# A change to a kernel

A Trainium2 kernel in raw Bass. Each change is traced through the code before it is run; then its result is given, and at the end why.

## The inputs

From the reference program:

~~~python
D_MODEL = 1024
BATCH = 1
SEQ = 512
DEPTH = 2
CHUNK = 64
N_MIXERS = 4
Q_BLOCK = 128
EPS = 1e-6
SUBLN_EPS = 1e-5
NEG = -1e30
N_BUCKETS = 32
MAX_DISTANCE = 128
N_ATT_HEADS = 8
DA_HEADS = N_ATT_HEADS
DA_DIM = D_MODEL // (2 * DA_HEADS)
DA_VDIM = 2 * DA_DIM
CONV_WIDTH = 31
SA_HEADS = N_ATT_HEADS
SA_DIM = D_MODEL // SA_HEADS
SA_LATENT = 256
IDX_HEADS = 8
IDX_DIM = 64
TOPK_MAX = 256
SA_QBLOCK = 64
SA_IN = D_MODEL + SA_LATENT + IDX_HEADS * IDX_DIM + IDX_DIM + IDX_HEADS
SG_CHUNK = 128
SG_WIDTH = 2 * D_MODEL
SG_GROUPS = 8
FFN_DIM = 2816
FFN_CONV = 3
kernel_name = "hybrid_streaming_interleaved_trunk"
~~~

The reference program's inputs, by name, type and shape:

~~~text
x: float32 [1, 512, 1024]
c: float32 [1, 1024]
rel_table: float32 [32, 8]
ada_w: float32 [2, 1024, 6144]
ada_b: float32 [2, 6144]
norm_g: float32 [2, 2, 1024]
final_g: float32 [1024]
da_w_in: float32 [1, 1024, 3072]
da_lam: float32 [1, 4, 64]
da_subln_g: float32 [1, 128]
da_w_out: float32 [1, 1024, 1024]
cv_w_pw1: float32 [1, 1024, 2048]
cv_b_pw1: float32 [1, 2048]
cv_w_dw: float32 [1, 31, 1024]
cv_b_dw: float32 [1, 1024]
cv_ln_g: float32 [1, 1024]
cv_ln_b: float32 [1, 1024]
cv_w_pw2: float32 [1, 1024, 1024]
cv_b_pw2: float32 [1, 1024]
sa_w_in: float32 [0, 1024, 1864]
sa_kv_g: float32 [0, 256]
sa_w_uk: float32 [0, 256, 8, 128]
sa_w_uv: float32 [0, 256, 8, 128]
sa_w_out: float32 [0, 1024, 1024]
sg_w_in: float32 [0, 1024, 4096]
sg_b_in: float32 [0, 4096]
sg_ln_g: float32 [0, 2048]
sg_ln_b: float32 [0, 2048]
sg_w_s: float32 [0, 8, 128, 128]
sg_b_s: float32 [0, 8, 128]
sg_w_out: float32 [0, 2048, 1024]
sg_b_out: float32 [0, 1024]
ff_w_up: float32 [2, 1024, 5632]
ff_w_dw: float32 [2, 3, 5632]
ff_b_dw: float32 [2, 5632]
ff_w_down: float32 [2, 2816, 1024]
~~~

## The kernel

This version passes the check below. Parts that the changes do not touch are left out, as marked.

~~~python
from contextlib import ExitStack
from math import exp
import numpy as np
import concourse.bass as bass
from concourse import mybir
F32 = mybir.dt.float32
F32R = mybir.dt.float32r
ALU = mybir.AluOpType
ACT = mybir.ActivationFunctionType
P = 128
D = 1024
S = 512
DK = D // P
HEADS = 8
# ... lines 15 to 24 left out
NEG = -1e30
HUGE = 3e38
KEYS_BACK = S - 1
RELS = KEYS_BACK + P
RELS_PAD = 640
DOWN_K = (8, 7, 7)
TRI = (0, 1, 3, 6, 10)
COPIES = 16
PARAMS = {}
PARAM_COLS = 0
for _name, _n in (("c", DK), ("ada_b", 96), ("norm_g", 32), ("final_g", DK), ("subln_g", 1),
                  ("b_pw1", 16), ("b_dw", 8), ("ln_g", 8), ("ln_b", 8), ("b_pw2", 8),
                  ("w_dw", 8 * TAPS), ("ff", 2 * FM * 8)):
    PARAMS[_name] = PARAM_COLS
    PARAM_COLS += _n
class Phase:
    def __init__(self, group, tile, per_group, groups):
        self.group, self.tile, self.per_group, self.groups = group, tile, per_group, groups
        self.bodies = groups // 2
    def chunks(self, j):
        return DOWN_K[j] if self in (DOWN0, DOWN1) else DK
    def after(self, per_group, groups):
        return Phase(self.group + self.groups, self.tile + self.per_group * self.groups, per_group, groups)
HEAD = Phase(0, 0, 3, HEADS)
OUT = HEAD.after(2, DK // 2)
UP0 = OUT.after(2, FM)
DOWN0 = UP0.after(3, DK)
PW1 = DOWN0.after(2, DK)
PW2 = PW1.after(2, DK // 2)
UP1 = PW2.after(2, FM)
DOWN1 = UP1.after(3, DK)
HEAD_FROM_2 = Phase(2, 6, 3, HEADS - 2)
PW1_FROM_2 = Phase(PW1.group + 2, PW1.tile + 4, 2, DK - 2)
LN_EXP_SET = 6
LATE_ORDER, LATE_FREE = (2, 4, 1, 3), (1, 2, 3, 4, 4, 4, 5, 5)
POOL_FINAL, FINAL_ORDER = 2, (2, 3, 0, 4, 5, 6, 1, 7)
LATE0 = 4 + 8 * HEADS
SQ_ORDER = (4, 5, 0, 1, 2, 3, 6, 7)
EARLY = 4
FIRST_AT = (0, DK, DK // 2, DK + DK // 2)
MID = 5
LATE = 7
MID_CH, LATE_CH = 12, 12 + MID
SHIFT = (0, 24, 48, 72)
# ... lines 69 to 79 stand in the diff
    def __init__(self):
        self.start, self.step, self.i, self.n = 0, 0, 0, 0
    def body(self, i):
        self.i, self.n = i, 0
    def loop(self, step):
        self.start, self.n, self.step = self.start + self.n, 0, step
    def tick(self):
        self.n += 1
        return 1
    def now(self, back=0):
        v = self.start + self.n - back
        return v + self.i * self.step if self.step else v
    def end_loop(self, bodies):
        assert self.n == self.step, (self.n, self.step)
        self.start += bodies * self.step
        self.step, self.i, self.n = 0, 0, 0
def trunk(nc, w_tiles, ada_w, params, x_in, consts, table, lam, scratch, out):
    with ExitStack() as ctx:
        cursor = [(nc.sbuf_base + 63) // 64 * 64]
        def at(name, shape, dtype, offset):
            return nc.alloc_sbuf_tensor_at(name, shape, dtype, offset=offset)
        offset_of = {}
        def sb(name, shape, dtype=F32):
            t = at(name, shape, dtype, cursor[0])
            offset_of[name] = cursor[0]
            cursor[0] += (4 * int(np.prod(shape[1:])) + 63) // 64 * 64
            return t
        def sem(name):
            return ctx.enter_context(nc.semaphore(name))
        x = sb("x", [P, DK, S])
        prm = sb("prm", [P, PARAM_COLS])
        mod = sb("mod", [P, 96])
        gain = sb("gain", [P, 4, DK])
        small = sb("small", [P, 64])
        cact = sb("cact", [P, DK])
        gated_bias = sb("gated_bias", [P, DK])
        ident = sb("ident", [P, P])
        ones = sb("ones", [P, P])
        ones_r = sb("ones_r", [P, P], F32R)
        big = cursor[0]
        a_hi = sb("a_hi", [P, FM, S], F32R)
        a_lo = sb("a_lo", [P, FM, S], F32R)
        end = cursor[0]
        w_raw = sb("w_raw", [P, 2, DK, P])
# ... lines 124 to 126 left out
        h_hi = sb("h_hi", [P, DK, S], F32R)
        h_lo = sb("h_lo", [P, DK, S], F32R)
# ... lines 129 to 146 left out
        bias = sb("bias", [P, HEADS, S])
# ... lines 148 to 170 left out
        homes_of_pieces += [offset_of[t] + piece_bytes * (2 + n) for t in ("h_hi", "h_lo") for n in range(2)]
# ... lines 172 to 178 left out
        acc_even = at("acc_even", [P, 3, S], F32, offset_of["h_lo"])
# ... lines 180 to 186 left out
        sig = sb("sig", [P, S])
# ... lines 188 to 192 left out
        psum = ctx.enter_context(nc.psum_tensor("psum", [P, 8, S], F32))
# ... lines 194 to 199 left out
        SUM_AT, SQ_AT = 0, 1
        DELTA_AT, RSTD_AT, SILU_AT = 4, 5, 6
        LAST_OUT = HEAD_OUT = 2
# ... lines 203 to 223 left out
        h_hi_ready = sem("h_hi_ready")
# ... lines 225 to 231 left out
        sig_ready, prod_ready = sem("sig_ready"), sem("prod_ready")
# ... lines 233 to 235 left out
        used = sem("used")
        ada_mm = sem("ada_mm")
# ... lines 238 to 244 left out
        sc_read = sem("sc_read")
# ... lines 246 to 250 left out
        u_ready, y_ready = sem("u_ready"), sem("y_ready")
# ... lines 252 to 254 left out
        def col(name, n=0):
            if isinstance(n, int):
                return prm[:, PARAMS[name] + n:PARAMS[name] + n + 1]
            return prm[:, bass.ds(n + PARAMS[name], 1)]
        def mcol(n):
            return mod[:, n:n + 1] if isinstance(n, int) else mod[:, bass.ds(n, 1)]
        def tile_of(t, n):
            return t[:, n, :] if isinstance(n, int) else t[:, bass.ds(n, 1), :].rearrange("p o s -> p (o s)")
        def f(t):
            return t.bitcast(F32)
        def lin(i, base, step):
            return base + step * i if isinstance(i, int) else i * step + base
        def piece(t, n):
            return t[n] if isinstance(n, int) else t[bass.ds(n, 1)].rearrange("o p n -> p (o n)")
# ... lines 269 to 273 left out
        def slot_of(ph, i, l):
            pg = ph.per_group
            if ph is OUT and isinstance(i, int) and i == 1 and l < 2:
# ... lines 277 to 297 left out
        def _(sp):
            sp.dma_start(prm[:], params).then_inc(params_in, 16)
            def load_tile(ph, i, l):
                pg = ph.per_group
                if not (isinstance(i, int) and ph.tile + 2 * pg * i + l < 2):
# ... lines 303 to 326 left out
            for lo in range(step):
                sp.dma_start(bias[lo:P:step],
# ... lines 329 to 334 left out
            def load_ada(it, c, n):
                if not (isinstance(it, int) and it == 0 and c == 0 and n < 2):
# ... lines 337 to 374 left out
            sp.wait_ge(used, DOWN0.group)
# ... lines 376 to 380 left out
            for l in range(4):
                load_tile(PW1, 0, l)
                for q in ((0, 1), (2, 3), (), ())[l]:
                    load_late(DOWN0.bodies - 1, q)
            with sp.Fori(1, PW1.bodies) as i:
                for l in range(4):
                    load_tile(PW1, i, l)
# ... lines 388 to 399 left out
        def _(pool):
            nc.gpsimd.memset(ones[:], 1.0).then_inc(ones_ready, 1)
# ... lines 402 to 407 left out
            def conv_part(i, c):
                pool.wait_ge(prod_ready, lin(i, POOL_TAPS * c + 2, 2 * POOL_TAPS))
                pool.wait_ge(y_ready, lin(i, c + 1, 2))
                b = POOL_TAPS * c
                nc.gpsimd.tensor_tensor(acc_p[:, c], prod[:, b % PRODS], prod[:, (b + 1) % PRODS],
                                        ALU.add).then_inc(pool_conv, 2)
                for n in range(2, pool_taps_of(2 * i + c) if isinstance(i, int) else POOL_TAPS):
                    pool.wait_ge(prod_ready, lin(i, b + n + 1, 2 * POOL_TAPS))
                    pool.wait_ge(pool_conv, lin(i, b + n, 2 * POOL_TAPS))
                    nc.gpsimd.tensor_tensor(acc_p[:, c], acc_p[:, c], prod[:, (b + n) % PRODS],
                                            ALU.add).then_inc(pool_conv, 1)
            def bias_copy(g, par):
                nc.gpsimd.tensor_copy(tmps[par][:], tile_of(bias, g)).then_inc(bias_ready, 1)
            def mask_add(h):
                nc.gpsimd.tensor_tensor(bias[:, h, S - P:S], bias[:, h, S - P:S], mask, ALU.add)\
# ... lines 423 to 447 left out
            for l in range(4):
                lo_tile(PW1, 0, l)
            with pool.Fori(0, PW1.bodies - 1) as i:
# ... lines 451 to 456 left out
            for c in range(2):
                conv_part(PW1.bodies - 1, c)
# ... lines 459 to 475 left out
        def _(act):
# ... lines 477 to 486 left out
            def slots_free(ph, i, c):
                act.wait_ge(used, lin(i, ph.group + c - 1, 2))
            def split_group(ph, i, c):
                slots_free(ph, i, c)
                for j in range(ph.per_group):
                    split_tile(ph, i, ph.per_group * c + j)
# ... lines 493 to 496 left out
            def load_table(function):
                if function == ACT.Ln:
                    load_ln_exp()
                else:
                    nc.scalar.activation(sm(TABLE), ones[:, 0:1], function)
            def inverse_rms(n):
                act.wait_ge(sq_added, DK * (n + 1))
                nc.scalar.activation(rms[:], psum[:, OB], ACT.Ln, bias=sm(EPS6), scale=1.0 / D).then_inc(log_ready, 1)
# ... lines 505 to 520 left out
            nc.scalar.activation(rms[:], psum[:, OB], ACT.Ln, bias=sm(EPS6), scale=1.0 / D).then_inc(log_ready, 1)
# ... lines 522 to 524 left out
            def hi_of_h(n, m):
                act.wait_ge(t_ready, 8 * n + m + 1)
                nc.scalar.activation(h_hi[:, m], turn(n, m), ACT.Identity,
                                     bias=mod[:, SHIFT[n] + m:SHIFT[n] + m + 1]).then_inc(h_hi_ready, 1)
# ... lines 529 to 549 left out
            nc.scalar.activation(ones_r[:], ones[:], ACT.Copy).then_inc(ones_rounded, 1)
# ... lines 551 to 567 left out
            def copy_v(it, c):
                act.wait_ge(used, lin(it, c + 1, 2))
                nc.scalar.activation(v_t[:], psum[:, 2], ACT.Copy).then_inc(v_copied, 1)
            def o_high(m):
                act.wait_ge(o_normed, m + 2)
                nc.scalar.activation(h_hi[:, m], o_t[:, m], ACT.Copy).then_inc(h_hi_ready, 1)
            def attend_act(it, c, splits, next_qk, highs=False):
                def exp_of(i, mp):
# ... lines 576 to 579 left out
                    nc.scalar.activation(to, z_of(i, mp), ACT.Exp, bias=sm(NM + 2 * i + mp), scale=-1.0,
# ... lines 581 to 631 left out
                for m in range(EARLY if isinstance(it, int) and c == 0 else 0):
                    o_high(m)
                act.wait_ge(ms_done, lin(it, c + 1, 2))
                nc.scalar.activation(o_sq[:], psum[:, OB], ACT.Ln, bias=sm(EPS5),
# ... lines 636 to 652 left out
            def residual_phase(ph, then, base, per_group):
                if ph.bodies == 2:
                    for c in range(2):
                        squares(0, c, base, per_group)
                        if ph is not OUT or c:
                            split_group(ph, 1, c)
                else:
                    with act.Fori(0, ph.bodies - 1) as i:
                        for c in range(2):
                            squares(i, c, base, per_group)
                            split_group(ph, i + 1, c)
                for c in range(2):
                    if c:
                        load_table(ACT.Ln)
                    squares(ph.bodies - 1, c, base, per_group)
                    if ph is DOWN1 and c == 0:
                        for m in range(POOL_FINAL):
                            act.wait_ge(sq_ready, 4 * DK + m + 1)
                            nc.scalar.activation(x[:, m], x[:, m], ACT.Copy, scale=col("final_g", m)).then_inc(final_gained, 1)
                    if then and c == 0:
                        split_group(then, 0, 0)
            def up_phase(ph, then, layer):
                def group(i, c, nxt):
                    w = [col("ff", lin(i, 8 * (FM * layer + c) + n, 16)) for n in range(8)]
                    m = lin(i, c, 2)
                    act.wait_ge(used, lin(i, ph.group + c + 1, 2))
                    if not (isinstance(i, int) and i == 0):
                        act.wait_ge(act_ready, lin(i, FM * layer + c - 1, 2))
                    nc.scalar.activation(taps_g[c], psum[:, 2 * c], ACT.Identity, bias=w[3],
                                         scale=w[2]).then_inc(pad_ready, 1)
                    nc.scalar.activation(taps_v[c], psum[:, 2 * c + 1], ACT.Identity, bias=w[7],
                                         scale=w[6]).then_inc(pad_ready, 1)
                    slots_free(nxt[0], nxt[1], nxt[2])
                    split_tile(nxt[0], nxt[1], nxt[0].per_group * nxt[2])
                    act.wait_ge(conv_g, lin(i, FM * layer + c + 1, 2))
                    nc.scalar.activation(psum[:, 2 * c], taps_g[c], ACT.Silu).then_inc(silu_done, 1)
                    split_tile(nxt[0], nxt[1], nxt[0].per_group * nxt[2] + 1)
                    act.wait_ge(gated, lin(i, FM * layer + c + 1, 2))
                    nc.scalar.activation(tile_of(a_hi, m), psum[:, 2 * c], ACT.Copy).then_inc(a_hi_done, 1)
                    for j in range(2, nxt[0].per_group):
                        split_tile(nxt[0], nxt[1], nxt[0].per_group * nxt[2] + j)
                load_table(ACT.Silu)
                for c in range(2):
                    group(0, c, (ph, 1, c))
                with act.Fori(1, ph.bodies - 1) as i:
                    load_table(ACT.Silu)
                    for c in range(2):
                        group(i, c, (ph, i + 1, c))
                for c in range(2):
                    group(ph.bodies - 1, c, (then, 0, c))
            residual_phase(OUT, UP0, 0, 2)
            norm_act(1, UP0)
            up_phase(UP0, DOWN0, 0)
# ... lines 706 to 725 stand in the diff
                    tap = TAPS - 1 - n
                    nc.scalar.activation(psum[:, bank], u_pad[:, c, tap:tap + S], ACT.Copy,
                                         scale=col("w_dw", TAPS * t + tap)).then_inc(acc_started, 1)
                for n in range(pool_taps_of(t)):
                    b = POOL_TAPS * c + n
                    if not (isinstance(i, int) and i == 0 and b < PRODS):
                        act.wait_ge(pool_conv, lin(i, b + 1 - PRODS, 2 * POOL_TAPS))
                    tap = col("w_dw", lin(i, TAPS * c + n, 2 * TAPS))
                    if n == 0:
                        nc.scalar.activation(prod[:, b % PRODS], u_pad[:, c, n:n + S], ACT.Identity,
                                             bias=col("b_dw", lin(i, c, 2)), scale=tap).then_inc(prod_ready, 1)
                    else:
                        nc.scalar.activation(prod[:, b % PRODS], u_pad[:, c, n:n + S], ACT.Copy,
                                             scale=tap).then_inc(prod_ready, 1)
                    if n == 3:
                        for step in beside:
                            step()
                if last:
                    split_group(*nxt)
            for i in range(PW1.bodies - 1):
                for c in range(2):
                    conv_group(i, c, (PW1, i + 1, c))
            def dev_square(n):
                m = SQ_ORDER[n]
                if m >= DK // 2:
                    act.wait_ge(y_ready, m + 3)
                else:
                    act.wait_ge(dev_ready, m + 1)
                nc.scalar.activation(dev_sq[:, n], y[:, m], ACT.Square).then_inc(devsq_ready, 1)
            dev_square(0)
            conv_group(PW1.bodies - 1, 0, (PW2, 0, 0))
            for n in range(1, 4):
                dev_square(n)
            conv_group(PW1.bodies - 1, 1, (PW2, 0, 1), [lambda n=n: dev_square(n) for n in range(4, DK - 1)])
            dev_square(DK - 1)
            load_table(ACT.Ln)
            act.wait_ge(delta_ready, 1)
            nc.scalar.activation(rstd[:], delta[:], ACT.Square).then_inc(delta_squared, 1)
            nc.scalar.activation(psum[:, DELTA_AT], delta[:], ACT.Copy).then_inc(delta_copied, 1)
            act.wait_ge(var_ready, 1)
            nc.scalar.activation(rstd[:], rstd[:], ACT.Ln, bias=sm(EPS6)).then_inc(log_ready, 1)
            act.wait_ge(log_ready, 4)
            nc.scalar.activation(psum[:, RSTD_AT], rstd[:], ACT.Exp, scale=-0.5).then_inc(ln_rstd, 1)
            load_table(ACT.Silu)
            for m in range(DK):
# ... lines 771 to 774 left out
                nc.scalar.activation(at_, y[:, m], ACT.Silu, bias=col("ln_b", m)).then_inc(ln_silu, 1)
                act.wait_ge(ln_silu, m + 1)
                nc.scalar.activation(h_hi[:, m], at_, ACT.Copy).then_inc(h_hi_ready, 1)
# ... lines 778 to 783 left out
        def _(pe):
            def mm3(dst, slot, k, rhs_hi, rhs_lo, first, last):
                nc.tensor.matmul(dst, w_hi[:, slot, k], rhs_hi, start=first, stop=False)
                nc.tensor.matmul(dst, w_hi[:, slot, k], rhs_lo, start=False, stop=False)
                return nc.tensor.matmul(dst, w_lo[:, slot, k], rhs_hi, start=False, stop=last)
            def mm2_hi(dst, slot, k, first):
                nc.tensor.matmul(dst, w_hi[:, slot, k], h_hi[:, k], start=first, stop=False)
                nc.tensor.matmul(dst, w_lo[:, slot, k], h_hi[:, k], start=False, stop=False)
            def mm1_lo(dst, slot, k, last):
                return nc.tensor.matmul(dst, w_hi[:, slot, k], h_lo[:, k], start=False, stop=last)
            def weights_ready(ph, i, c, tiles):
                pe.wait_ge(lo_done, lin(i, ph.tile + ph.per_group * c + tiles, 2 * ph.per_group))
            def ada_product(bank, *totals, at_=0):
                for j in range(at_, at_ + 4):
                    for n, total in enumerate(totals):
                        last = nc.tensor.matmul(psum[:, bank, j:j + 1], total[:, P * (j - at_):P * (j - at_ + 1)], ones[:, 0:1],
                                                start=(n == 0), stop=(n == len(totals) - 1))
                last.then_inc(ada_mm, 1)
            def square_sum(n, last):
                first = DK * (n + 1) - last
                pe.wait_ge(sq_added, first)
                nc.tensor.matmul(psum[:, OB], ones[:], rms[:], start=True, stop=False)
                for m in range(DK - last, DK):
                    pe.wait_ge(sq_ready, DK * n + m + 1)
                    nc.tensor.matmul(psum[:, OB], ones[:], tmps[m % 2][:], start=False,
                                     stop=(m == DK - 1)).then_inc(sq_added, 1)
            def keep_warm(n):
                with pe.Fori(0, n):
                    nc.tensor.matmul(psum[:, WARM, 0:P], ones[:], ones[:], start=True, stop=True)
            def first_part(ch, k, j):
                nc.tensor.matmul(first_to(ch, j), ada_first[4 * ch + k // 2][:, k % 2, P * j:P * (j + 1)],
                                 cact[:, k:k + 1], start=(k == PE_PARTS[ch][0]),
                                 stop=(ch == 3 and k == PE_PARTS[ch][-1]))
            def first_parts(ch):
                for k in PE_PARTS[ch]:
                    pe.wait_ge(ada_first_landed[4 * ch + k // 2], 16)
                    for j in range(4):
                        first_part(ch, k, j)
            def parts_apart(ch):
                for j in range(4):
                    for k in PE_PARTS[ch]:
                        if j == 0:
                            pe.wait_ge(ada_first_landed[4 * ch + k // 2], 16)
                        first_part(ch, k, j)
            def first_product(ch):
                pe.wait_ge(ada_used, 8 * (ch + 1))
                for j in range(4):
                    last = nc.tensor.matmul(first_to(ch + ch // 3, j), first_sums[ch][:, P * j:P * (j + 1)],
                                            ones[:, 0:1], start=ch >= 2, stop=True)
                last.then_inc(ada_mm, 1)
            def stay_warm(n, bank=TABLE_AT):
                with pe.Fori(0, n):
                    nc.tensor.matmul(psum[:, bank, 0:P], ones[:], ones[:], start=True, stop=True)
            pe.wait_ge(ones_ready, 1)
            stay_warm(14)
            pe.wait_ge(act_setup, 1)
            first_parts(0)
            pe.wait_ge(sq_added, DK)
            nc.tensor.matmul(psum[:, OB], ones[:], rms[:], start=True, stop=True).then_inc(first_sum, 1)
            stay_warm(6)
            first_product(0)
            first_parts(1)
            first_product(1)
            pe.wait_ge(consts_in, 32)
            nc.tensor.matmul(psum[:, TABLE_AT], tab[:], onehot[:, 0:S], start=True, stop=True)\
              .then_inc(pt_done, 1)
            pe.wait_ge(sc_read, 2)
            nc.tensor.matmul(psum[:, 2, 0:RELS_PAD - S], tab[:], onehot[:, S:RELS_PAD],
# ... lines 852 to 862 stand in the diff
                v_last = mm3(psum[:, 2], 2, k, h_hi[:, k], h_lo[:, k], k == 0, k == DK - 1)
                if k == DK - 1:
                    v_last.then_inc(used, 1)
            weights_ready(HEAD, 0, 0, 2)
            first_qk(0)
            first_qk(1)
            weights_ready(HEAD, 0, 0, 3)
            pe.wait_ge(pt_read, 2)
            first_v(0)
            first_v(1)
            for k in range(2, 4):
                first_qk(k)
                first_v(k)
            parts_apart(3)
            first_product(2)
            first_product(3)
            stay_warm(6)
            for k in range(4, DK):
                first_qk(k)
            for k in range(4, DK):
                first_v(k)
            pe.wait_ge(consts_in, 48)
            def head_products(it, c, steps, base=0):
                h = lin(it, c + base, 2)
                ph, cc = HEAD, (c + base) % 2
                i2 = it if base + c < 2 else it + 1
                weights_ready(ph, i2, cc, 2)
                pe.wait_ge(qk_lo, lin(it, 2 * (c + base), 4))
                for k in range(DK):
                    q_last = mm3(psum[:, 0], 3 * cc, k, h_hi[:, k], h_lo[:, k], k == 0, k == DK - 1)
                    if k == DK - 1:
                        q_last.then_inc(q_done, 1)
                    k_last = mm3(psum[:, 1], 3 * cc + 1, k, h_hi[:, k], h_lo[:, k], k == 0, k == DK - 1)
                    if k == DK - 1:
                        k_last.then_inc(k_done, 1)
                    for step in steps.get(k, ()):
                        step()
                weights_ready(ph, i2, cc, 3)
                pe.wait_ge(v_copied, h)
                for k in range(DK):
                    v_last = mm3(psum[:, 2], 3 * cc + 2, k, h_hi[:, k], h_lo[:, k], k == 0, k == DK - 1)
                    if k == DK - 1:
                        v_last.then_inc(used, 1)
                    for step in steps.get(DK + k, ()):
# ... lines 907 to 961 left out
            def out_chunk(c, k):
# ... lines 963 to 965 left out
                for j in range(2):
                    last = mm3(psum[:, 2 * c + j], 3 * c + j, k, h_hi[:, k], h_lo[:, k], k == 0, k == DK - 1)
                if k == DK - 1:
                    last.then_inc(used, 1)
# ... lines 970 to 981 left out
            def last_pair(ph):
                weights_ready(ph, 1, 1, 2)
                for j in range(2):
                    for k in range(DK):
                        last = mm3(psum[:, 2 + j], slot_of(ph, 1, 2 + j), k, h_hi[:, k], h_lo[:, k], k == 0, k == DK - 1)
                    last.then_inc(used if j else tile_used, 1)
            def pair(ph, i, c, ready=None, beside=()):
                weights_ready(ph, i, c, 2)
                for k in range(DK):
                    if ready is not None:
                        pe.wait_ge(h_hi_ready, ready + k + 1)
                        for j in range(2):
                            mm2_hi(psum[:, 2 * c + j], slot_of(ph, i, 2 * c + j), k, k == 0)
                        pe.wait_ge(h_ready, ready + k + 1)
                        for j in range(2):
                            last = mm1_lo(psum[:, 2 * c + j], slot_of(ph, i, 2 * c + j), k, k == DK - 1)
                    for j in range(2 if ready is None else 0):
                        last = mm3(psum[:, 2 * c + j], slot_of(ph, i, 2 * c + j), k, h_hi[:, k], h_lo[:, k],
# ... lines 1000 to 1003 left out
                last.then_inc(used, 1)
# ... lines 1005 to 1020 left out
            def down(ph, layer):
                def group(i, c):
                    weights_ready(ph, i, c, 3)
                    n = 0
                    for j in range(3):
                        for k in range(DOWN_K[j]):
                            if isinstance(i, int) and i == 0 and c == 0:
                                pe.wait_ge(act_ready, FM * layer + n + 1)
                            last = mm3(psum[:, 2 * c], 3 * c + j, k, a_hi[:, n], a_lo[:, n], n == 0, n == FM - 1)
                            n += 1
                    last.then_inc(used, 1)
                for c in range(2):
                    pe.wait_ge(act_ready, FM * (layer + 1) - 1 + c)
                    group(0, c)
                return group
# ... lines 1036 to 1040 left out
            def late_ada(total, first, n):
                pe.wait_ge(ada_used, lin(n, 8 * (first + 1), 8))
                pe.wait_ge(sc_read, lin(n, LATE0 + first - MID_CH, 1))
                ada_product(4, total[:])
            def up0_pair(i, c):
                pe.wait_ge(act_ready, lin(i, c - 1, 2))
                pair(UP0, i, c)
            for c in range(2):
                pair(UP0, 0, c, 2 * DK)
            with pe.Fori(1, MID + 1) as i:
                up0_pair(i, 0)
                late_ada(acc_mid, MID_CH, i - 1)
                up0_pair(i, 1)
            with pe.Fori(MID + 1, UP0.bodies) as i:
                for c in range(2):
                    up0_pair(i, c)
            group = down(DOWN0, 0)
            with pe.Fori(1, DOWN0.bodies) as i:
                for c in range(2):
                    pe.wait_ge(x_done, lin(i, DK + c - 1, 2))
                    group(i, c)
            def last_ada(q):
                pe.wait_ge(ada_used, 8 * (LATE_CH + q + 1))
                total = acc_last[:] if q == 6 else acc_odd[:, q // 2, 0:S] if q % 2 else acc_even[:, q // 2]
                if q < 5:
                    ada_product(WARM, total, at_=4 * q)
                else:
                    ada_product(LAST_OUT, total, at_=4 * (q - 5))
            last_ada(0)
            square_sum(2, 1)
            for q in LATE_ORDER:
                last_ada(q)
            def pe_taps(t):
                pe.wait_ge(diag_ready, sum(pe_taps_of(n) for n in range(t + 1)))
                pe.wait_ge(u_ready, t + 1)
                if t:
                    pe.wait_ge(y_ready, t + 2)
                for n in range(pe_taps_of(t)):
                    tap = pool_taps_of(t) + n
                    last = nc.tensor.matmul(psum[:, TAPS_PE], diag[:, t % 2, n], u_pad[:, t % 2, tap:tap + S],
                                            start=(n == 0), stop=(n == pe_taps_of(t) - 1))
                last.then_inc(taps_mm, 1)
            def shift_sum(m):
                pe.wait_ge(y_ready, m + 3)
                last = nc.tensor.matmul(psum[:, SHIFT_AT], ones[:], y[:, m], start=(m == 0),
# ... lines 1086 to 1101 stand in the diff
                                 stop=(n == DK - 1)).then_inc(dsq_mm, 1)
            for t in range(DK):
                beside = [lambda t=t: pe_taps(t - 1)] if t else []
                if 2 <= t < 2 + SHIFT_TILES:
                    beside.append(lambda t=t: shift_sum(t - 2))
                if t == 1:
                    pe.wait_ge(sc_read, LATE0 + MID + 1)
                if t >= 2:
                    pe.wait_ge(u_ready, t - 1)
# ... lines 1111 to 1120 stand in the diff
            pairs(PW2, 4 * DK, x_done, 2 * DK, 2)
            square_sum(3, 2)
            keep_warm(12)
            pairs(UP1, 5 * DK, act_ready, FM, 1)
            group = down(DOWN1, 1)
            with pe.Fori(1, DOWN1.bodies) as i:
                for c in range(2):
                    pe.wait_ge(x_done, lin(i, 3 * DK + c - 1, 2))
                    group(i, c)
            square_sum(4, 1)
        @block.vector
        def _(dve):
            own = Count()
            V = nc.vector
            V.memset(sm(EPS5), SUBLN_EPS).then_inc(dve_step, own.tick())
            V.memset(sm(EPS6), EPS).then_inc(dve_step, own.tick())
            def lambda_sums():
                dve.wait_ge(lam_in, 16)
                dve.wait_ge(params_in, 16)
                V.tensor_tensor(lam_p[:], lam_t[:, 0:4:2], lam_t[:, 1:4:2], ALU.mult).then_inc(dve_step, own.tick())
                dve.wait_ge(dve_step, own.now())
                V.reduce_sum(sm(LSUM, 2), lam_p[:], mybir.AxisListType.X).then_inc(dve_setup, 1)
                V.tensor_scalar(sm(SUB_G), col("subln_g"), 1.0 - LAMBDA_INIT, None, ALU.mult).then_inc(o_normed, 1)
            def add_squares(n, buf):
                dve.wait_ge(sq_ready, n)
                V.tensor_tensor(rms[:], rms[:], tmps[buf][:], ALU.add).then_inc(sq_added, 1)
            dve.wait_ge(dve_step, own.now())
            def ada_part(buf, k, total, first_at):
                scalar = cact[:, k:k + 1]
                if k == 0:
                    V.tensor_scalar(total, buf, scalar, None, ALU.mult).then_inc(ada_used, 1)
                else:
                    dve.wait_ge(ada_used, first_at)
                    V.scalar_tensor_tensor(out=total, in0=buf, scalar=scalar, in1=total,
                                           op0=ALU.mult, op1=ALU.add).then_inc(ada_used, 1)
            def first_squares():
                for m in range(1, DK):
                    dve.wait_ge(sq_ready, m + 1)
                    if m >= 2:
                        dve.wait_ge(sq_added, m)
                    V.tensor_tensor(rms[:] if m == DK - 1 else psum[:, FIRST_SQ], psum[:, FIRST_SQ], tmps[m % 2][:],
                                    ALU.add).then_inc(sq_added, 2 if m == 1 else 1)
            def first_chunk(ch):
                mine = [k for k in range(DK) if k not in PE_PARTS[ch]]
# ... lines 1165 to 1203 left out
            def norm_tiles(n, lo, hi):
                for m in range(lo, hi + 1):
# ... lines 1206 to 1211 left out
                    if m > lo:
                        if n == 2:
                            dve.wait_ge(ada_mm, LATE_CH + LATE_FREE[m - 1])
                        dve.wait_ge(h_hi_ready, HI_AT[n] + m)
                        V.scalar_tensor_tensor(out=h_lo[:, m - 1], in0=turn(n, m - 1),
                                               scalar=mod[:, SHIFT[n] + m - 1:SHIFT[n] + m],
                                               in1=f(h_hi[:, m - 1]), op0=ALU.add, op1=ALU.subtract)\
# ... lines 1219 to 1238 left out
            def norm(n):
# ... lines 1240 to 1245 left out
                for m in range(POOL_FINAL, DK):
                    V.scalar_tensor_tensor(out=x[:, m], in0=x[:, m], scalar=col("final_g", m),
# ... lines 1248 to 1265 left out
            def o_low(m):
                dve.wait_ge(h_hi_ready, DK + m + 1)
                V.tensor_tensor(h_lo[:, m], o_t[:, m], f(h_hi[:, m]), ALU.subtract).then_inc(h_ready, 1)
            def attend(it, c, next_qk, lows=False):
# ... lines 1270 to 1319 left out
                def ada_out():
                    dve.wait_ge(ada_mm, lin(it, CH0 + c + 1, 2))
                    ch4 = lin(it, 4 * (CH0 + c), 8)
                    to = mod[:, ch4:ch4 + 4] if isinstance(it, int) else mod[:, bass.ds(ch4, 4)]
                    b4 = lin(it, PARAMS["ada_b"] + 4 * (CH0 + c), 8)
                    ab = prm[:, b4:b4 + 4] if isinstance(it, int) else prm[:, bass.ds(b4, 4)]
# ... lines 1326 to 1334 left out
                for m in range(EARLY if isinstance(it, int) and c == 0 else 0):
# ... lines 1336 to 1362 left out
            def residual(i, c, ph, base, per_group, gate, last=False):
                by_tile = last and per_group == 2
                if not by_tile:
                    dve.wait_ge(used, lin(i, ph.group + c + 1, 2))
                for j in range(per_group):
                    if by_tile and j == 0:
                        dve.wait_ge(tile_used, 1 if ph is OUT else 2)
                    elif by_tile:
                        dve.wait_ge(used, ph.group + 4)
# ... lines 1372 to 1384 left out
            def mid_out(n):
                dve.wait_ge(ada_mm, lin(n, MID_CH + 1, 1))
                c4 = lin(n, 4 * MID_CH, 4)
                to = mod[:, c4:c4 + 4] if isinstance(n, int) else mod[:, bass.ds(c4, 4)]
                b4 = lin(n, PARAMS["ada_b"] + 4 * MID_CH, 4)
                ab = prm[:, b4:b4 + 4] if isinstance(n, int) else prm[:, bass.ds(b4, 4)]
                V.tensor_tensor(to, psum[:, 4, 0:4], ab, ALU.add).then_inc(sc_read, 1)
            def late_out(lo, hi, sums):
                dve.wait_ge(ada_mm, LATE_CH + hi)
                first, b = 4 * LATE_CH + 4 * lo, PARAMS["ada_b"] + 4 * LATE_CH + 4 * lo
                V.tensor_tensor(mod[:, first:first + 4 * (hi - lo)], sums, prm[:, b:b + 4 * (hi - lo)],
                                ALU.add).then_inc(sc_read, 1)
                dve.wait_ge(sc_read, LATE0 + MID + (1 if hi < LATE else 2))
# ... lines 1398 to 1402 left out
            def up(layer):
                def group(i, c):
                    w = [col("ff", lin(i, 8 * (FM * layer + c) + n, 16)) for n in range(8)]
# ... lines 1406 to 1425 left out
                if layer == 0:
                    group(0, 0)
                    mid_pieces(0, 0)
                    group(0, 1)
                    mid_pieces(0, 1)
                    own.loop(4)
                    with dve.Fori(1, MID) as i:
                        own.body(i - 1)
                        group(i, 0)
                        mid_out(i - 1)
                        mid_pieces(i, 0)
                        group(i, 1)
                        mid_pieces(i, 1)
                    own.end_loop(MID - 1)
                    group(MID, 0)
                    mid_out(MID - 1)
                    group(MID, 1)
                first = MID + 1 if layer == 0 else 0
                own.loop(4)
                with dve.Fori(first, FM // 2) as i:
                    own.body(i - first)
                    for c in range(2):
                        group(i, c)
# ... lines 1449 to 1457 left out
            def late_pieces(i, c):
                for q in range(4 * c, 4 * c + 4):
                    dve.wait_ge(ada_late_landed[q % 4], lin(i, 16 * (c + 1), 32))
                    for kk in range(2):
                        k = 2 * (q % 4) + kk
                        total = acc_last[:] if isinstance(i, int) else tile_of(acc_odd[:, :, 0:S] if c else acc_even, i)
                        ada_part(ada_late[:, q % 4, kk], k, total,
                                 lin(i, 8 * (LATE_CH + c) + k, 16))
            def down0(i):
                for c in range(2):
                    last = isinstance(i, int) and i == DOWN0.bodies - 1 and c == 1
# ... lines 1469 to 1475 left out
            late_out(0, 5, psum[:, WARM, 0:20])
# ... lines 1477 to 1484 left out
            def first_merge(t):
                dve.wait_ge(pool_conv, POOL_TAPS * t + pool_taps_of(t))
# ... lines 1487 to 1493 left out
                dve.wait_ge(merged, t + 1)
                V.tensor_tensor(y[:, t], psum[:, TAPS_PE], y[:, t], ALU.add).then_inc(y_ready, 1)
            def conv(t):
                c, shifted = t % 2, t >= DK // 2
                w = [col("w_dw", TAPS * t + n) for n in range(TAPS)]
                dve.wait_ge(sig_ready, t + 1)
                V.scalar_tensor_tensor(out=u_pad[:, c, TAPS - 1:], in0=psum[:, 2 * c], scalar=col("b_pw1", t),
                                       in1=sig[:], op0=ALU.add, op1=ALU.mult).then_inc(u_ready, 1)
                if t:
                    first_merge(t - 1)
                    second_merge(t - 1)
                    last_merge(t - 1)
                if shifted:
                    dve.wait_ge(u_ready, t + 1)
                    V.scalar_tensor_tensor(out=psum[:, ACC_B], in0=u_pad[:, c, TAPS - 2:TAPS - 2 + S],
                                           scalar=w[TAPS - 2], in1=psum[:, SHIFT_AT], op0=ALU.mult,
                                           op1=ALU.subtract).then_inc(dve_step, own.tick())
                if shifted:
                    m = t - DK // 2
                    dve.wait_ge(y_ready, m + 3)
                    V.tensor_tensor(y[:, m], y[:, m], psum[:, SHIFT_AT], ALU.subtract).then_inc(dev_ready, 1)
                for n in range(TAPS - 3, pool_taps_of(t) + pe_taps_of(t) - 1, -1):
                    total = psum[:, ACC_A if n % 2 == 0 else ACC_B]
                    if n == TAPS - 3:
                        dve.wait_ge(acc_started, 2 * t + 1 if not shifted else DK // 2 + t + 1)
                    elif n == TAPS - 4 and not shifted:
                        dve.wait_ge(acc_started, 2 * t + 2)
                    else:
                        dve.wait_ge(dve_step, own.now(back=1))
                    V.scalar_tensor_tensor(out=total, in0=u_pad[:, c, n:n + S], scalar=w[n], in1=total,
                                           op0=ALU.mult, op1=ALU.add).then_inc(dve_step, own.tick())
            for t in range(DK // 2):
                conv(t)
            dve.wait_ge(ysum_mm, 1)
            V.tensor_scalar(psum[:, SHIFT_AT], psum[:, SHIFT_AT], 1.0 / (P * SHIFT_TILES), None, ALU.mult)\
             .then_inc(shift_ready, 1)
            dve.wait_ge(shift_ready, 1)
            for t in range(DK // 2, DK):
                conv(t)
            first_merge(DK - 1)
            second_merge(DK - 1)
            last_merge(DK - 1)
            dve.wait_ge(ysum_mm, 2)
            V.tensor_scalar(delta[:], psum[:, SUM_AT], 1.0 / D, None, ALU.mult).then_inc(delta_ready, 1)
            dve.wait_ge(dsq_mm, DK)
# ... lines 1539 to 1545 stand in the diff
            dve.wait_ge(ln_rstd, 1)
            dve.wait_ge(dve_step, own.now())
            for m in range(DK + 1):
                if m >= 2:
                    dve.wait_ge(pool_mean, min(m, DK - 1) - 1)
# ... lines 1551 to 1556 stand in the diff
                     .then_inc(h_ready, 1)
            clear_sum(3)
            for i in range(PW2.bodies):
                for c in range(2):
                    residual(i, c, PW2, 2 * DK, 2, GATE[2], last=2 * i + c == 3)
            norm(3)
            up(1)
            clear_sum(4)
            with dve.Fori(0, DOWN1.bodies - 1) as i:
                for c in range(2):
                    residual(i, c, DOWN1, 3 * DK, 1, GATE[3])
            for c in range(2):
                residual(DOWN1.bodies - 1, c, DOWN1, 3 * DK, 1, GATE[3], last=c == 1)
            norm(4)
def bucket(rel):
    n, half = abs(rel), N_BUCKETS // 2
    exact = half // 2
    b = n if n < exact else min(half - 1, exact + sum(n ** 8 >= 8 ** 8 * 16 ** k for k in range(1, exact + 1)))
    return b + (half if rel > 0 else 0)
def shape_constants():
    k = np.zeros((P, RELS_PAD + 2 * P), np.float32)
    for w in range(RELS):
        k[bucket(w - KEYS_BACK), w] = 1.0
    k[:, RELS_PAD + P:] = np.eye(P)
    chunk = np.arange(P) // CHUNK
    k[:, RELS_PAD:RELS_PAD + P] = np.where(chunk[None, :] <= chunk[:, None], 0.0, NEG)
    return k
def kernel(**inputs):
    import concourse.bacc as bacc
    from concourse.bass_utils import run_bass_kernel_spmd as run
    a = {n: np.asarray(v) for n, v in inputs.items()}
    def columns(v):
        return np.moveaxis(v.reshape(*v.shape[:-1], -1, P), -1, 0).reshape(P, -1)
    def tiles(w, outs):
        k = w.shape[0] // P
        t = w.reshape(k, P, -1, P)[:, :, outs].transpose(2, 1, 0, 3)
        return t.reshape(len(outs), P, k * P)
    def down_tiles(w):
        t = np.zeros((DK, 3, P, D), np.float32)
        whole = tiles(w, list(range(DK)))
        at = 0
        for j, k in enumerate(DOWN_K):
            t[:, j, :, 0:k * P] = whole[:, :, at:at + k * P]
            at += k * P
        return t.reshape(3 * DK, P, D)
    pairs = lambda n: [m + n * j for m in range(n) for j in range(2)]
    w_tiles = np.concatenate([
        tiles(a["da_w_in"][0], [m + HEADS * j for m in range(HEADS) for j in range(3)]),
        tiles(a["da_w_out"][0], list(range(DK))),
# ... lines 1606 to 1629 left out
~~~

## The check

Each version is built for the chip and then run in the instruction-level simulator with its race detector on. The run must end, and the outputs must be finite and agree with the reference within bounds. A version can fail by a data race, a semaphore race, a deadlock, NaN or inf, wrong values, a read of memory that it has not written, or a refusal by the build. The simulator fills memory that was never written with NaN and refuses most reads of bytes that still belong to an earlier tile.

## Change 1, to the kernel above

~~~diff
--- before.py
+++ after.py
@@ -69,11 +69,11 @@
 GATE = (16, 40, 64, 88)
 HI_AT = (0, 2 * DK, 3 * DK, 5 * DK)
 POOL_TAPS, PE_TAPS = 8, 3
-MORE_PE_TAPS = {4: 1, 5: 1, 6: 3, 7: 6}
+MORE_PE_TAPS = {4: 1, 5: 1, 6: 3, 7: 5}
 def pe_taps_of(t):
     return PE_TAPS + MORE_PE_TAPS.get(t, 0)
 def pool_taps_of(t):
-    return POOL_TAPS - 1 if t == DK - 1 else POOL_TAPS
+    return POOL_TAPS
 PRODS = POOL_TAPS
 SHIFT_TILES = 3
 class Count:
@@ -706,20 +706,20 @@
             residual_phase(DOWN0, PW1, DK, 1)
             norm_act(2, PW1)
             def conv_group(i, c, nxt, beside=()):
-                act.wait_ge(used, lin(i, PW1.group + c + 1, 2))
-                if not (isinstance(i, int) and i == 0 and c == 0):
-                    act.wait_ge(u_ready, lin(i, c, 2))
-                nc.scalar.activation(sig[:], psum[:, 2 * c + 1], ACT.Sigmoid,
-                                     bias=col("b_pw1", lin(i, DK + c, 2))).then_inc(sig_ready, 1)
                 t, last = 2 * i + c, 2 * i + c == DK - 1
-                if not last:
-                    split_group(*nxt)
                 if i:
                     act.wait_ge(taps_mm, t - 1)
                 for n in range(pe_taps_of(t)):
                     nc.scalar.activation(diag[:, c, n], ident[:], ACT.Copy,
                                          scale=col("w_dw", lin(i, TAPS * c + pool_taps_of(t) + n, 2 * TAPS)))\
                       .then_inc(diag_ready, 1)
+                act.wait_ge(used, lin(i, PW1.group + c + 1, 2))
+                if not (isinstance(i, int) and i == 0 and c == 0):
+                    act.wait_ge(u_ready, lin(i, c, 2))
+                nc.scalar.activation(sig[:], psum[:, 2 * c + 1], ACT.Sigmoid,
+                                     bias=col("b_pw1", lin(i, DK + c, 2))).then_inc(sig_ready, 1)
+                if not last:
+                    split_group(*nxt)
                 act.wait_ge(u_ready, t + 1)
                 act.wait_ge(merged, t)
                 for n, bank in enumerate((ACC_A, ACC_B) if t < DK // 2 else (ACC_A,)):
@@ -852,11 +852,14 @@
                              start=True, stop=True).then_inc(pt_done, 1)
             stay_warm(2, FIRST_OUT)
             def first_qk(k):
+                pe.wait_ge(h_hi_ready, k + 1)
+                for j in range(2):
+                    mm2_hi(psum[:, j], j, k, k == 0)
                 pe.wait_ge(h_ready, k + 1)
-                q_last = mm3(psum[:, 0], 0, k, h_hi[:, k], h_lo[:, k], k == 0, k == DK - 1)
+                q_last = mm1_lo(psum[:, 0], 0, k, k == DK - 1)
                 if k == DK - 1:
                     q_last.then_inc(q_done, 1)
-                k_last = mm3(psum[:, 1], 1, k, h_hi[:, k], h_lo[:, k], k == 0, k == DK - 1)
+                k_last = mm1_lo(psum[:, 1], 1, k, k == DK - 1)
                 if k == DK - 1:
                     k_last.then_inc(k_done, 1)
             def first_v(k):
@@ -1086,16 +1089,18 @@
                                         stop=(m == SHIFT_TILES - 1))
                 if m == SHIFT_TILES - 1:
                     last.then_inc(ysum_mm, 1)
-            def dev_sums(n):
+            def dev_sum(n):
                 m = SQ_ORDER[n]
                 if m >= DK // 2:
                     pe.wait_ge(y_ready, m + 3)
                 else:
                     pe.wait_ge(dev_ready, m + 1)
-                if m >= SHIFT_TILES:
-                    last = nc.tensor.matmul(psum[:, SUM_AT], ones[:], y[:, m], start=(n == 0), stop=(n == DK - 1))
+                if m < SHIFT_TILES:
+                    return
+                last = nc.tensor.matmul(psum[:, SUM_AT], ones[:], y[:, m], start=(n == 0), stop=(n == DK - 1))
                 if n == DK - 1:
                     last.then_inc(ysum_mm, 1)
+            def dev_sq_sum(n):
                 pe.wait_ge(devsq_ready, n + 1)
                 pe.wait_ge(shift_ready, 1)
                 nc.tensor.matmul(psum[:, SQ_AT], ones[:], dev_sq[:, n], start=(n == 0),
@@ -1111,10 +1116,16 @@
                 pair(PW1, t // 2, t % 2, 3 * DK if t < 2 else None, beside)
             pe.wait_ge(u_ready, DK - 1)
             for n in range(4):
-                dev_sums(n)
+                dev_sum(n)
+                dev_sq_sum(n)
             pe_taps(DK - 1)
-            for n in range(4, DK):
-                dev_sums(n)
+            for n in range(4, DK - 2):
+                dev_sum(n)
+                dev_sq_sum(n)
+            for n in range(DK - 2, DK):
+                dev_sum(n)
+            for n in range(DK - 2, DK):
+                dev_sq_sum(n)
             for q in (5, 6):
                 last_ada(q)
             keep_warm(11)
@@ -1539,7 +1550,6 @@
             dve.wait_ge(delta_squared, 1)
             V.scalar_tensor_tensor(out=rstd[:], in0=psum[:, SQ_AT], scalar=1.0 / D, in1=rstd[:],
                                    op0=ALU.mult, op1=ALU.subtract).then_inc(var_ready, 1)
-            late_out(5, LATE, psum[:, LAST_OUT, 0:8])
             dve.wait_ge(delta_copied, 1)
             for m in range(2):
                 V.tensor_tensor(y[:, m], y[:, m], psum[:, DELTA_AT], ALU.subtract).then_inc(dve_step, own.tick())
@@ -1551,6 +1561,8 @@
                 if m < DK:
                     V.scalar_tensor_tensor(out=y[:, m], in0=y[:, m], scalar=col("ln_g", m), in1=psum[:, RSTD_AT],
                                            op0=ALU.mult, op1=ALU.mult).then_inc(ln_t, 1)
+                if m == 1:
+                    late_out(5, LATE, psum[:, LAST_OUT, 0:8])
                 if m:
                     dve.wait_ge(h_hi_ready, 4 * DK + m)
                     V.tensor_tensor(h_lo[:, m - 1], psum[:, SILU_AT + (m - 1) % 2], f(h_hi[:, m - 1]), ALU.subtract)\
~~~

### Trace

1. The diff, in order.
 - Constants: `MORE_PE_TAPS[7]` goes from 6 to 5 and `pool_taps_of` is always 8. This touches diag, prod, `diag_ready`, `prod_ready` and `pool_conv`.
 - `conv_group` on ScalarE: the `taps_mm` wait and the diag writes move ahead of the `used` wait, the sigmoid and `split_group`.
 - `first_qk` on TensorE: high products now run on `h_hi_ready`, low ones on `h_ready`; banks 0 and 1, slots 0 and 1.
 - `dev_sums` is split into `dev_sum` (bank 0, `ysum_mm`) and `dev_sq_sum` (bank 1, `dsq_mm`); the last two of each kind are regrouped.
 - `late_out(5, LATE, ...)` on VectorE moves from before `delta_copied` to trip m=1 of the normalisation loop; bank 2, mod columns, `sc_read`.

2. Tap partition at t=7. Before: Pool 7, PE 3+6=9, total 16. After: Pool 8, PE 3+5=8, total 16. The VectorE loop `range(TAPS - 3, pool_taps_of(t) + pe_taps_of(t) - 1, -1)` still stops at tap 16. ScalarE diag n uses tap 8+n and `pe_taps` reads `tap = pool_taps_of(t) + n`, the same 8 to 15. Diag row 7 is now the last one used, where row 8 was used before, so the extent shrinks. No tap is lost or doubled.

3. Pool counts at t=7. `conv_part(3, 1)` increments by 2, then by 1 for n=2..7, which makes 8. Counts run from 56 to 64. `first_merge(7)` waits for `POOL_TAPS * t + pool_taps_of(t)` = 64, which is reached. `prod_ready` ends at 64, and the last Pool wait is 48+8+7+1 = 64. ScalarE writes `prod[:, 7]` for t=7 at b=15 after `pool_conv` >= 48+16-8 = 56, which is the last addition of t=6, the reader of that slot. For n=0 the wait is 49, and the first Pool addition jumps 48 to 50 once it has read slots 0 and 1. This closes.

4. Diag reuse under the new order. For t>=2, `act.wait_ge(taps_mm, t - 1)` stands before the writes of `diag[:, c]`. `taps_mm` reaches t-1 when `pe_taps(t-2)`, the last reader of that half, completes. The skill page on TensorE states that matmuls complete in program order, so the increment covers all of its taps. `diag_ready` totals match the sum that `pe_taps` waits for.

5. Does the early `taps_mm` wait make a cycle, as `split_group` and the sigmoid now stand behind it? Take t=4.
 - ScalarE waits for `taps_mm` >= 3, from `pe_taps(2)` beside pair 3. Pair 3 needs weights split in `conv_group` t=1, which is past.
 - `pe_taps(2)` needs diag of t=2, `u_ready` >= 3 and `y_ready` >= 4. By `shift_sum`, y[m] finished means `y_ready` m+3, so 4 means y[1].
 - y[1] is merged in VectorE `conv(2)`, after sigmoid 2, the Pool products of t=1 and `pe_taps(1)` in pair 2. `shift_sum(1)`, also beside pair 3, wants `y_ready` >= 4, the same event.
 - None needs ScalarE at t=4.

 At t=7 the wait is 6, from `pe_taps(5)` in pair 6. It needs y[4], merged in `conv(5)`, all earlier. At t=2 the wait is 1, from `pe_taps(0)` in pair 1, needing `u_ready` >= 1. No cycle.

6. Squares around the last groups. `dev_square(0)` takes m=4 and waits for `y_ready` 7, from `conv(5)`. `dev_square(1)` takes m=5 and waits for 8, from `conv(6)`. For n=2,3, m=0,1 need `dev_ready` 1 and 2, from `conv(4)` and `conv(5)`. Beside t=7 come m=2, 3, 6; m=3 and m=6 need `conv(7)`, whose sigmoid precedes the `n == 3` point. Besides that sigmoid, `conv(7)` needs Pool products of t=6, `pe_taps(6)` beside pair 7 and `acc_started` of t=7, all issued before that point. It closes.

7. Diag at t=0 and t=1. With i=0 there is no `taps_mm` wait, and t=0 now writes diag before any PW1 `used` wait. Are the bytes free? The address of diag is in left-out lines, so this cannot be shown completely. If it lies over a_hi or a_lo, their reader is the DOWN0 matmuls. `norm_act(2, PW1)` comes first on ScalarE, and `hi_of_h` waits for `t_ready`; those VectorE tiles need the inverse RMS of all of x, and the residuals needed `used`. So such a reader is ordered. Only an overlap with a late adaLN accumulator, read by `last_ada`, would lose its protection; no printed line shows one. Source operands ident and `w_dw` are old constants. Some risk stays.

8. Sigmoid to its neighbours: `sig` still waits for `used` of its own pair and `u_ready` >= t. The following `acc_started` and prod writes still wait for `u_ready` t+1 and `merged` t. The added order holds nothing that these need.

9. `first_qk` sums. `HI_AT[0]` is 0 and `hi_of_h` increments once per tile, so `h_hi_ready` >= k+1 covers `h_hi[:, k]`. `weights_ready(HEAD, 0, 0, 2)` precedes and covers w_hi and w_lo of slots 0 and 1. Bank 0 and bank 1 each begin with start=True at k=0, then get w_lo·h_hi, then w_hi·h_lo after `h_ready`. Each bank holds a single group, so interleaving banks clears nobody's bits. The three products are the same. `stop` and the two increments stand on the k=7 low matmuls. `first_v(k)` follows `first_qk(k)`, which still waited for `h_ready` k+1.

10. Could banks 0 or 1 be in use between `h_hi_ready` 1 and `h_ready` 1? TABLE_AT is neither: `stay_warm(6)` writes it with start=True amid the open q and k groups. The same holds for the targets of chunks 2 and 3, written after `first_qk(3)`. Chunk 0 and 1 results feed shift and scale, so they are read before the first high tile exists. The square sum was closed by `pe.wait_ge(sq_added, DK)`. If `turn(0, m)` lay there, later turns (m=2 and on) would already meet the open q and k groups. This closes as far as the printed lines go.

11. The split device sums. `if m < SHIFT_TILES: return` skips m=0,1,2 only; n=7 has m=7 and still increments `ysum_mm` to 2. SUM_AT starts at n=0 (m=4) and stops at n=7. SQ_AT gets all eight, `dsq_mm` 8. For n=6,7 the plain sums now precede the squares. VectorE may read bank 0 for delta while PE writes bank 1: different banks, which the skill page on PSUM permits. y is changed by VectorE only after `dsq_mm` 8 and `delta_copied`, and `dev_square(7)` stands before the delta copy on ScalarE. No reader is overtaken.

12. `late_out(5, 7)` at m=1. It waits for `ada_mm` 24, given by `last_ada(6)`, whose PE predecessors need nothing from this VectorE loop. It reads bank 2 columns 0..7 and writes mod columns 88..95, which are `GATE[3]`, first needed in DOWN1. No deadlock.

13. Bank 2 reuse. PW2's c=1 pair writes bank 2. Its c=0 pair in the `ready` form waits for `h_ready` up to 4*DK+8, and the first increment of that set comes from `h_lo[:, 0]`, issued on VectorE after `late_out`. So the bank 2 read precedes the c=1 pair, given the body of `pair`; the body of `pairs` is left out. `keep_warm` uses WARM, and ScalarE writes banks 6 and 7. ln_t 2 is issued before `late_out`, so ScalarE does not starve.

14. Weighing. Every printed count closes and no cycle appears. The riskiest new access is the t=0 diag write without PW1's `used`; for a_hi/a_lo bytes it is closed by `act.wait_ge(t_ready, 8 * n + m + 1)`. Next is the later bank 2 read, closed by `pe.wait_ge(h_ready, ready + k + 1)`. The residual danger is a data race through an unseen overlap. The forecast is a pass.

Verdict before the run: it passes the check (chance of passing: 83 in 100).

### Result

The version passed the check.

## Why change 1 passed

A near version failed with a data race:

~~~text
PsumBankConflict: PSUM bank conflict (core 0): PE WRITE(psum) and the earlier DVE READ(psum) both use PSUM bank 2, partitions 0-31, and nothing orders them: the earlier instruction is DVE instruction #974 and engine PE is only synchronized with DVE instructions through #973.
Prior Instruction I-7589 : DVE TensorTensor wait:S[ada_mm]>=24 out=[dt.float32@mod_51_set+88:[[96, 128], [1, 8]]] in=[dt.float32@psum_set+1024:[[4096, 128], [1, 8]], dt.float32@prm_50_set+96:[[793, 128], [1, 8]]] op=AluOpType.add  update:S[sc_read]++1
[cut]
~~~

From that version to this one:

~~~diff
--- before.py
+++ after.py
@@ -1562,9 +1562,10 @@
                     V.scalar_tensor_tensor(out=y[:, m], in0=y[:, m], scalar=col("ln_g", m), in1=psum[:, RSTD_AT],
                                            op0=ALU.mult, op1=ALU.mult).then_inc(ln_t, 1)
+                if m == 1:
+                    late_out(5, LATE, psum[:, LAST_OUT, 0:8])
                 if m:
                     dve.wait_ge(h_hi_ready, 4 * DK + m)
                     V.tensor_tensor(h_lo[:, m - 1], psum[:, SILU_AT + (m - 1) % 2], f(h_hi[:, m - 1]), ALU.subtract)\
                      .then_inc(h_ready, 1)
-            late_out(5, LATE, psum[:, LAST_OUT, 0:8])
             clear_sum(3)
             for i in range(PW2.bodies):
~~~

The place most easily broken is the bank 2 read in `late_out(5, LATE, psum[:, LAST_OUT, 0:8])`, because PW2's c=1 pair writes banks 2 and 3. TensorE learns of VectorE's progress through `h_ready`. In this version `late_out` stands under `if m == 1:`, ahead of the `h_lo[:, 0]` subtraction that gives the first `h_ready` increment of this set. `late_out` also waits on `sc_read` for its own sum, so the read is finished before that increment. The printed `pair` waits with `pe.wait_ge(h_ready, ready + k + 1)`, with ready = 4*DK for PW2; the body of `pairs` is not printed.

In the near version the same call stood after the loop. Its message names the read: `ada_mm` >= 24, `psum_set+1024`, output `mod` from column 88, DVE #974. TensorE was synchronized only through #973, likely the last `h_lo` subtraction. The two versions differ only in that call's place, so the placement is what orders the read before the write.

The deciding rule, from the message and the PSUM page, is that two engines' accesses to one bank and quadrant must be ordered. The first kernel was protected too: its call stood before the whole loop. The conflict on a chip was not run.

The trace in hindsight. The forecast was right. Step 13 decided it: it found the c=1 pair's write to bank 2 and the `h_ready` increment that follows `late_out`. Step 12's numbers recount: 17+7 = 24, and columns 88 to 95.

One false step, 11: "y is changed by VectorE only after `dsq_mm` 8 and `delta_copied`". `conv` also subtracts `psum[:, SHIFT_AT]` from y earlier, gated by `y_ready` m+3, and announces it with `dev_ready`, for which the sums wait.

Steps 7, 10 and 13 rested partly on left-out lines: the address of diag, the banks of `turn` and `TABLE_AT`, and the body of `pairs`. The pass settles those doubts for the checker.

To carry over. When a VectorE read of a PSUM bank is moved in a kernel where TensorE later writes that bank, find the semaphore TensorE waits on before that write, and check that the read still stands before the VectorE increment that meets the wait.
